# A change to a kernel

A Trainium2 kernel in raw Bass. Each change is traced through the code before it is run; then its result is given, and at the end why.

## The inputs

From the reference program:

~~~python
D_MODEL = 2048
BATCH = 1
SEQ = 256
DEPTH = 1
DEC_BATCH = 8
DEC_SEQ = 1
PAST_LEN = 256
PAGE_SIZE = 128
RWKV_HEADS = 16
RWKV_HEAD_DIM = 64
D_RWKV = RWKV_HEADS * RWKV_HEAD_DIM
D_DECAY_LORA = 64
D_ICLR_LORA = 64
D_GATE_LORA = 160
D_RWKV_PROJ = 3 * D_RWKV + D_DECAY_LORA + D_ICLR_LORA + D_GATE_LORA
RWKV_LN_EPS = 64e-5
ATT_HEAD_DIM = 64
ATT_GROUPS = ((128, 1), (512, 4), (2048, 16))
HEADS_PER_GROUP = 4
ATT_HEADS = HEADS_PER_GROUP * len(ATT_GROUPS)
D_ATT = ATT_HEADS * ATT_HEAD_DIM
ROPE_THETA = 10000.0
D_FF = 5632
N_IN = D_RWKV_PROJ + 3 * D_ATT + 2 * D_MODEL
NORM_EPS = 1e-6
NEG_INF = -1e30
kernel_name = "hybrid_rwkv7_dilated_attn_macaron_step"
~~~

The reference program's inputs, by name, type and shape:

~~~text
x_prompt: float32 [1, 256, 2048]
x_sample: float32 [8, 1, 2048]
state_rwkv_shift: float32 [1, 8, 3360]
state_rwkv_wkv: float32 [1, 8, 16, 64, 64]
cache_att_w128: float32 [1, 8, 128, 2, 4, 64]
cache_att_w512: float32 [1, 8, 256, 2, 4, 64]
cache_att_w2048: float32 [1, 8, 256, 2, 4, 64]
ffn1_norm: float32 [1, 2048]
ffn1_w_in: float32 [1, 2048, 11264]
ffn1_w_out: float32 [1, 5632, 2048]
mix_norm: float32 [1, 2048]
w_in: float32 [1, 2048, 9760]
b_gate: float32 [1, 4096]
rwkv_mu: float32 [1, 3360]
rwkv_w0: float32 [1, 1024]
rwkv_w2: float32 [1, 64, 1024]
rwkv_a0: float32 [1, 1024]
rwkv_a2: float32 [1, 64, 1024]
rwkv_g2: float32 [1, 160, 1024]
rwkv_k_k: float32 [1, 1024]
rwkv_k_a: float32 [1, 1024]
rwkv_r_k: float32 [1, 16, 64]
rwkv_ln_w: float32 [1, 1024]
rwkv_ln_b: float32 [1, 1024]
w_branch_rwkv: float32 [1, 1024, 2048]
attn_q_norm: float32 [1, 64]
attn_k_norm: float32 [1, 64]
w_branch_attn: float32 [1, 768, 2048]
w_out: float32 [1, 2048, 2048]
ffn2_norm: float32 [1, 2048]
ffn2_w_in: float32 [1, 2048, 11264]
ffn2_w_out: float32 [1, 5632, 2048]
~~~

## The kernel

This version passes the check below. Parts that the changes do not touch are left out, as marked.

~~~python
from contextlib import ExitStack
import numpy as np
import concourse.bass as bass
from concourse import mybir
F32 = mybir.dt.float32
F32R = mybir.dt.float32r
ACT = mybir.ActivationFunctionType
ALU = mybir.AluOpType
AX = mybir.AxisListType
P = 128
SEQ, DEC = 256, 8
T = SEQ + DEC
# ... lines 13 to 18 left out
HEADS, HD = 16, 64
D_RW = HEADS * HD
# ... lines 21 to 23 left out
A_HEADS, HPG = 12, 4
D_AT = A_HEADS * HD
AT = D_AT // P
GROUPS = ((128, 1), (512, 4), (2048, 16))
# ... lines 28 to 33 stand in the diff
SST_TILE = 24
SBUF_LO, MIX_AT = 16512, 131136
EPS = 1e-6
LN_EPS = 64e-5
DECAY = float(np.exp(-0.5))
SCALE = HD ** -0.5
# ... lines 40 to 49 left out
for f in (1, 2):
    part = []
    for q, kt in enumerate(FFN_PARTS):
        part += [(f"ffn{f}_in{q}", 2 * kt, DT), (f"ffn{f}_out{q}", DT, kt)]
    PHASES += part if f == 2 else part + [
        ("lora", 3, DT), ("qkv", 3 * AT, DT), ("rkv", 3 * RT, DT), ("gates", 2 * DT, DT),
        ("bb", DT, AT), ("ba", DT, RT), ("out", DT, DT)]
# ... lines 57 to 65 left out
def constants():
# ... lines 67 to 69 left out
    c["blocks"] = np.kron(np.eye(2), np.ones((HD, HD)))
# ... lines 71 to 98 left out
        for q0, keys in ((0, P), (P, SEQ)):
# ... lines 100 to 104 left out
CAT, at = {}, 0
# ... lines 106 to 112 left out
PAR, at = {}, 0
# ... lines 114 to 117 left out
KEYS = (P, C, C // 4)
KOFF = (0, P, P + C)
NKEYS = sum(KEYS)
ROWS = 32 * (HPG - 1) + DEC
SOFF = [at + g for g, at in enumerate(KOFF)]
# ... lines 123 to 141 left out
def build(nc, ins, outs, side, xs):
    with ExitStack() as ctx:
        at_free, at_mix, tile = [SBUF_LO], MIX_AT, 4 * T
        def put(name, at, shape, dt=F32):
            return nc.alloc_sbuf_tensor_at(name, [P] + shape, dt, offset=at)
        def sb(name, shape, dt=F32):
            at = at_free[0]
            at_free[0] = at + -(-4 * int(np.prod(shape[1:])) // 32) * 32
            return put(name, at, shape[1:], dt)
# ... lines 151 to 155 left out
        at_x = at_free[0]
# ... lines 157 to 184 left out
        def split_hi(u, i, n):
# ... lines 186 to 188 left out
            act.activation(whi[:, u % RING, 0:n], raw[:, u % RING, 0:n], ACT.Copy).then_inc(hi_done, 1)
# ... lines 190 to 199 left out
        def products(name, n, i, parts, before=None, quarters=(0, 1, 2, 3)):
# ... lines 201 to 206 left out
            for q in quarters:
# ... lines 208 to 210 left out
                for c in range(h // 2, h) if q % 2 else range(h // 2):
                    bank, k, kt, xhi, xlo = tiles[q // 2 * h + c]
# ... lines 213 to 217 left out
                    mm = pe.matmul(bank[:, 0:T], lo, xhi[:, k], start=False, stop=(k == kt - 1))
                if q % 2:
                    mm.then_inc(half_done, 1)
# ... lines 221 to 232 left out
        def h_act(r, n, i=0):
            m = n + BODY * i
            act.activation(hhi[:, m], x[:, m], ACT.Copy, scale=gained(r, n, i)).then_inc(hhi_done, 1)
# ... lines 236 to 245 left out
        def x_squares_dve():
            for q in range(1, 4):
                dve.wait_ge(xsq_done, q + 1)
                dve.tensor_tensor(sq[:, 0:4], sq[:, 0:4], sq[:, 4 * q:4 * q + 4], ALU.add)
                dve.drain()
            dve.tensor_tensor(sq[:, 0:2], sq[:, 0:2], sq[:, 2:4], ALU.add)
            dve.drain()
            dve.tensor_tensor(acc, sq[:, 0], sq[:, 1], ALU.add).then_inc(xsum_done, 1)
        def squares(gp, r):
            for n in range(DT):
# ... lines 256 to 260 left out
                else:
# ... lines 262 to 265 left out
                    gp.tensor_tensor(acc, acc, sqt, ALU.add).then_inc(ssum_done, 1)
# ... lines 267 to 274 left out
        def root_act(r):
            act.wait_ge(ss_done, r + 1)
            act.activation(rstd[:], banks[7][:, 0:T], ACT.Sqrt, scale=1.0 / D, bias=eps[:, 0:1]).then_inc(root_done, 1)
        def rstd_dve(r):
            dve.wait_ge(root_done, r + 1)
            dve.reciprocal(rstd[:], rstd[:])
            dve.drain()
# ... lines 282 to 323 left out
        def ffn_dve(f, r):
            for q in range(len(FFN_PARTS)):
# ... lines 326 to 328 left out
                def hidden(n, i):
# ... lines 330 to 336 left out
                    elif n == 0 and r == 0:
                        x_squares_dve()
                def leave(n, i):
# ... lines 340 to 344 left out
                    else:
                        dve.wait_ge(silu_done, pairs + j + 1 + 2 * i)
                        dve.tensor_tensor(silu[:, slot], silu[:, slot], rstd[:], ALU.mult)
                        dve.drain()
                        block_done(dve, name, n, i)
                        dve.tensor_tensor(prod[:, slot], silu[:, slot], result(name, n)[:, 0:T], ALU.mult).then_inc(evac, 1)
                        dve.drain()
                        dve.tensor_copy(mhi[:, m], prod[:, slot])
                        dve.drain()
                        dve.tensor_tensor(mlo[:, m], prod[:, slot], mhi[:, m].bitcast(F32), ALU.subtract).then_inc(mid_done, 1)
                def add(n, i):
# ... lines 356 to 358 left out
                    dve.scalar_tensor_tensor(x[:, m], result(out, n)[:, 0:T], 0.5, x[:, m], ALU.mult,
                                             ALU.add).then_inc(evac, 1)
                    if last:
                        dve.drain()
                        h_dve(r + 1, n, i)
                walk(dve, name, hidden, BODY if first else 0)
                walk(dve, out, add)
        cst = sb("cst", [P, COS0])
        par = sb("par", [P, NPAR])
        stg = sb("stg", [P, 2, T])
        last = sb("last", [P, 3 * RT + 3, DEC + 1])
        nka = sb("nka", [P, RT])
# ... lines 371 to 378 stand in the diff
        iclr = rkv[:, 3 * RT:]
        kkey = put("kkey", at_mix + 32 * tile, [RT, T])
        wlog = put("wlog", at_mix + 40 * tile, [RT, T])
        lora = put("lora", at_mix + 48 * tile, [3, T])
        at_d = at_mix + 51 * tile
        qkv = put("qkv", at_d, [3 * AT, T])
        ob = qkv[:, 0:AT]
        cossin = put("cossin", at_d + 31296, [2, T])
        qn = put("qn", at_d + 33408, [4, T])
        w2a2 = put("w2a2", at_d + 37632, [D_RW])
        qs = put("qs", at_d + 41728, [2, T])
        kca = put("kca", at_x, [DEC, 2 * NSCORE])
        vca = [put("vca0", at_mix + 8 * tile, [DEC // 2, 3, HPG * HD]), put("vca1", at_d + 19008, [DEC // 2, 3, HPG * HD])]
        qd = put("qd", at_x + 13504, [AT, DEC * DEC])
        pd = put("pd", at_x, [3, HPG, 32])
        vrow = put("vrow", at_x + 3072, [3, P])[0:ROWS]
        ss = put("ss", at_d + 34464, [NSCORE])[0:ROWS]
        smx = put("smx", at_d + 37856, [3])[0:ROWS]
        kvs = put("kvs", at_d + 37888, [AT, SEQ])[0:DEC]
# ... lines 398 to 407 stand in the diff
        ab, ak = mat("ab", at_d, 2 * C), mat("ak", at_d + 4096, 2 * C)
        tm, qm, state = mat("tm", at_d + 8192), mat("qm", at_d + 10240), mat("state", at_d + 12288)
        vt, bt, kt_ = mat("vt", at_d + 14336), mat("bt", at_d + 16384), mat("kt", at_d + 18432)
        m1 = mat("m1", at_d + 20480)
        zm = [mat("zm0", at_mix + 40 * tile), mat("zm1", at_mix + 40 * tile + 2048)]
        w1, um = mat("w1", at_mix + 40 * tile + 4096), mat("um", at_mix + 40 * tile + 6144)
        sst = put("sst", at_d + 25600, [PAIRS, DEC, HD])
        wdec = put("wdec", at_d + 44032, [PAIRS, DEC])
        st = put("st", at_d + 41984, [DEC, HD])
        gates = put("gates", at_d, [2 * DT, T])
        oah = put("oah", at_d + 33792, [RT, T], F32R)
        oal = put("oal", at_mix + 32 * tile, [RT, T], F32R)
        g2a, g2b = put("g2a", at_x + 12672, [D_RW]), put("g2b", at_mix + 40 * tile, [D_RW])
        gn = put("gn", at_mix + 40 * tile + 4096, [2, T])
        mghi, mglo = put("mghi", at_mix, [DT, T], F32R), put("mglo", at_mix + DT * tile, [DT, T], F32R)
        mg = put("mg", at_d + 42240, [2, T])
        def cc(name, lo=0, n=None):
            at, width = CAT[name]
            return cst[:, at + lo:at + (width if n is None else lo + n)]
        def bcast(ap2, n):
            return ap2.unsqueeze(2).to_broadcast([P, ap2.shape[1], n])
        def over(ap2, a):
            return ap2.unsqueeze(1).to_broadcast([P, a, ap2.shape[1]])
# ... lines 431 to 433 left out
        A4 = banks[AUX:AUX + 4]
        def half(p):
            return slice(HD * p, HD * p + HD)
        def by_head(bank):
            return bank[:].rearrange("p (j n) -> p j n", n=C)
# ... lines 439 to 450 left out
        score_pe, score_out, max_done, exp_done, sum_done, prob_done, prob_pe, prob_out, value_pe, value_out, ob_done = map(sem, (
            "score_pe", "score_out", "max_done", "exp_done", "sum_done", "prob_done", "prob_pe", "prob_out", "value_pe", "value_out",
            "ob_done"))
        kk_sq, kk_ss, kk_root, kk_done, cum_done, decay_done, prep, ob_high = map(sem, (
            "kk_sq", "kk_ss", "kk_root", "kk_done", "cum_done", "decay_done", "prep", "ob_high"))
# ... lines 456 to 477 left out
        def mix_pool(gp):
# ... lines 479 to 491 left out
            for q in range(4):
                evicted(gp, *(("lora", 0), ("lora", 1), ("lora", 2), ("qkv", 0))[q])
                gp.dma_start(xs[:, 4 * q:4 * q + 4], x[:, 4 * q:4 * q + 4]).then_inc(x_out, 16)
            gp.wait_ge(x_out, 64)
            for q in range(4):
                evicted(gp, "qkv", 2 + 2 * q)
                gp.dma_start(kca[:, 2 * q:2 * q + 2], ins["kcache"][:, 2 * q:2 * q + 2]).then_inc(cache_in, 16)
            for h in range(2):
                evicted(gp, "qkv", 10 + 2 * h)
# ... lines 501 to 503 left out
            gp.wait_ge(q_add, 2 * AT)
            evicted(gp, "qkv", 3 * AT - 1)
            gp.dma_start(outs["pkv"], qkv[:, AT:3 * AT, 0:SEQ]).then_inc(pkv_out, 16)
            gp.wait_ge(u_act, 1)
            for g in range(3):
                gp.dma_start(outs[f"skv{g}"][:, KOUT[g] - 1].rearrange("b (s f) -> b s f", s=2), kvs[:, g::3]
                             ).then_inc(kvs_out, 16)
            gp.wait_ge(kvs_out, 48)
# ... lines 512 to 518 stand in the diff
                gp.dma_start(sst[:, 2 * q:2 * q + 2], ins["swkv"][:, 2 * q:2 * q + 2]).then_inc(sst_in[q], 16)
            gp.wait_ge(shift_v, 3 * RT + 3)
            gp.dma_start(outs["last"], last[:]).then_inc(mixst, 16)
            for n in range(SPILL):
# ... lines 523 to 546 left out
        def act_shift(m, dst, mu):
            act.wait_ge(evac, BANKS + m[0] + 1)
            act.activation(last[:, mu], pst[:, m[1] % 2, SEQ - 1:T], ACT.Copy)
            act.activation(dst, pst[:, m[1] % 2], ACT.Copy, scale=nmu[:, mu:mu + 1]).then_inc(shift_a, 1)
        def mix_act():
# ... lines 552 to 557 left out
            for n in range(3 * AT):
                hi("qkv", n, 0)
                if n == 0:
                    act.wait_ge(shift_v, 3)
                    act.activation(lora[0:HD, 0], lora[0:HD, 0], ACT.Tanh)
                    act.activation(lora[:, 1:3], lora[:, 1:3], ACT.Sigmoid).then_inc(lora_act, 1)
                if 2 <= n <= 5:
                    for k in range(4 * (n - 2), 4 * (n - 1)):
                        act.wait_ge(lora_pe, k + 1)
                        dst, bias = (wlog, "w0") if k % 2 == 0 else (iclr, "a0")
                        act.activation(dst[:, k // 2], A4[k % 4][:, 0:T], ACT.Sigmoid, bias=pp(bias, k // 2, 1)
                                       ).then_inc(lora_out, 1)
                if 4 <= n < 4 + 2 * AT:
                    t = n - 4
                    evicted(act, "qkv", t)
                    if t >= 4:
                        act.wait_ge(q_nrm, t - 3)
                    act.activation(qn[:, t % 4], qkv[:, t], ACT.Square).then_inc(q_sq, 1)
                hi("qkv", n, 1)
                if n >= 6:
                    q_sqrt(n - 6)
            for m in range(3 * RT):
                hi("rkv", m, 0)
                if 3 <= m < 3 + RT:
# ... lines 582 to 588 stand in the diff
                if 2 <= m < 2 + RT:
                    t = m - 2
                    act.wait_ge(shift_v, 3 + t + 1)
                    act.activation(kkey[:, t], K_[:, t], ACT.Square, scale=pp("kk", t, 1)).then_inc(kk_sq, 1)
                    if t >= 3:
# ... lines 594 to 600 stand in the diff
                    act.wait_ge(q_add, 2 * AT)
                    for g in range(3):
                        ins_ = act.activation(new_keys(g), qkv[:, AT + 2 * g:AT + 2 * g + 2, SEQ:T], ACT.Copy)
                    ins_.then_inc(key_in, 1)
                    act.wait_ge(u_pe, 1)
                    for q in range(3):
                        ins_ = act.activation(kvs[:, 2 * q:2 * q + 2], A4[1 + q][0:DEC, :].rearrange("b (t p) -> b t p", p=SEQ),
                                              ACT.Copy)
                    ins_.then_inc(u_act, 1)
                elif m == 4:
                    act.wait_ge(u_vec, 2)
                    act.activation(ss, A4[1][0:ROWS, 0:NSCORE], ACT.Exp, scale=SCALE, bias=smx[:, 1:2], accum_out=smx[:, 2:3])
                    act.drain()
                    act.sem_inc(u_act, 1)
                elif m == 5:
                    act.wait_ge(u_pe, 3)
                    act.activation(vrow, A4[2][0:ROWS, 0:3 * P].rearrange("p (g n) -> p g n", n=P), ACT.Copy)
                    for g, nk in enumerate(KEYS):
                        for p in range(2):
                            ins_ = act.activation(
                                pd[0:nk, g, :, 4 * p:4 * p + 28:9],
                                A4[1][0:nk, g * P:g * P + P].rearrange("p (c n) -> p c n", n=32)[:, :, 4 * p:4 * p + 4], ACT.Copy)
                    ins_.then_inc(u_act, 1)
                elif m == 8:
                    act.wait_ge(vtok_pe, 1)
                    for q in range(3):
# ... lines 627 to 637 stand in the diff
                    act.activation(obh[:], ob, ACT.Copy).then_inc(ob_high, 1)
                if m == 11:
                    act.activation(wdec[:], wlog[:, :, SEQ:T], ACT.Exp, scale=-DECAY)
                if m in SUMS_AT:
# ... lines 642 to 647 left out
            for c in range(NCH):
# ... lines 649 to 651 left out
                act.activation(vt[:], by_head(A4[2]), ACT.Copy)
                act.activation(bt[:], by_head(A4[3]), ACT.Copy).then_inc(vb_out, 1)
                hi("gates", b, 1)
                for lv in range(1, 6):
                    act.wait_ge(m1_pe, 5 * c + lv)
                    act.activation(m1[:], by_head(A4[0]), ACT.Copy).then_inc(m1_out, 1)
                    hi("gates", b + (1 + lv) // 2, (1 + lv) % 2)
                    if lv == 1:
                        act.wait_ge(kt_pe, c + 1)
                        act.activation(kt_[:], by_head(A4[3]), ACT.Copy).then_inc(kt_out, 1)
                act.wait_ge(w1_pe, c + 1)
                act.activation(w1[:], by_head(A4[2]), ACT.Copy).then_inc(w1_out, 1)
                act.wait_ge(um_pe, c + 1)
                act.activation(um[:], by_head(A4[0]), ACT.Copy).then_inc(um_out, 1)
                hi("gates", b + 3, 1)
            for f in range(TAIL):
# ... lines 668 to 675 left out
                if 1 <= f <= RT:
                    act.wait_ge(var_pe, f)
                    act.activation(gn[:, (f - 1) % 2], A4[1][:, 0:T], ACT.Sqrt, bias=eps[:, 1:2]).then_inc(std_done, 1)
                if 2 <= f <= 1 + RT:
                    t = f - 2
                    act.wait_ge(aff_in, t + 1)
                    act.activation(kkey[:, t], kkey[:, t], ACT.Identity, scale=pp("lnw", t, 1), bias=pp("lnb", t, 1)
# ... lines 683 to 689 left out
            def opened(m):
                act.activation(gates[:, m], gates[:, m], ACT.Sigmoid,
                               bias=par[:, bass.ds(PAR["bg"][0] + m, 1)]).then_inc(gate_done, 1)
            def high(m, slot):
                act.wait_ge(mg_done, m + 1)
                act.activation(mghi[:, m], mg[:, slot], ACT.Copy).then_inc(mg_high, 1)
# ... lines 696 to 707 left out
            walk(act, "out", residual)
        def rkv_shift(m):
            mu = (m + RT) if m < RT else (m - RT if m < 2 * RT else m)
            act_shift((FIRST["rkv"] + m, m), rkv[:, m], mu)
# ... lines 712 to 743 stand in the diff
        def mixed(k, n, dst, mu):
            res = pst[:, n % 2]
            dve.wait_ge(shift_a, k)
            dve.scalar_tensor_tensor(dst[:, 1:SEQ], res[:, 0:SEQ - 1], pp("mu", mu, 1), dst[:, 1:SEQ], ALU.mult, ALU.add)
            dve.scalar_tensor_tensor(dst[:, SEQ:T], shiftt[:, mu], pp("mu", mu, 1), dst[:, SEQ:T], ALU.mult, ALU.add
# ... lines 749 to 752 left out
        def mix_dve():
            dve.wait_ge(par_in, 32)
            dve.tensor_scalar(nmu[:], pp("mu"), -1.0, 1.0, ALU.mult, ALU.add)
            dve.tensor_scalar(nka[:], pp("ka"), -1.0, 1.0, ALU.mult, ALU.add).then_inc(pre_done, 1)
            for n in range(3):
# ... lines 758 to 761 left out
                if n == 2:
                    for bank in (1, 2):
                        dve.memset(A4[bank][:, T:], 0.0)
                    dve.drain()
                mixed(n + 1, n, lora[:, n], 3 * RT + n)
            dve.wait_ge(rope_in, 16)
            for n in range(3 * AT):
                lo("qkv", n, 0)
# ... lines 770 to 773 left out
                lo("qkv", n, 1)
# ... lines 775 to 779 left out
            for m in range(3 * RT):
                lo("rkv", m, 0)
                if m == 0:
                    qkv_out(3 * AT - 1)
                else:
                    out_of_psum("rkv", m - 1)
                if m < 2:
                    rotated(2 * AT - 2 + m)
                if m == 0:
                    dve.memset(qd[:], 0.0)
                    dve.drain()
                    for p in range(2):
                        ins_ = dve.tensor_copy(
# ... lines 793 to 802 stand in the diff
                    removal_key(REMOVAL_AT[m])
                lo("rkv", m, 1)
                if m:
                    rkv_mixed(m - 1)
                if m in SUMS_AT:
                    decays(SUMS_AT[m])
                if m == 3:
                    dve.wait_ge(u_pe, 2)
                    dve.tensor_reduce(smx[:, 0:1], A4[1][0:ROWS, 0:NSCORE], AX.X, ALU.max)
                    dve.drain()
                    dve.tensor_scalar(smx[:, 1:2], smx[:, 0:1], -SCALE, None, ALU.mult).then_inc(u_vec, 1)
                    dve.memset(pd[:], 0.0)
                elif m == 4:
                    dve.wait_ge(u_act, 2)
                    dve.reciprocal(smx[:, 2:3], smx[:, 2:3])
                    dve.drain()
                    dve.tensor_scalar(ss, ss, smx[:, 2:3], None, ALU.mult).then_inc(u_vec, 1)
                elif m == 6:
                    dve.wait_ge(u_pe, 4)
                    for g in range(3):
                        new = SOFF[g] + KEYS[g]
                        ins_ = dve.scalar_tensor_tensor(vrow[:, g], vrow[:, g], ss[:, new:new + 1],
                                                        A4[1][0:ROWS, g * P:g * P + P], ALU.mult, ALU.add)
                    ins_.then_inc(u_vec, 1)
                elif m == 7:
                    dve.wait_ge(u_pe, 5)
                    for p in range(2):
                        ins_ = dve.tensor_copy(
# ... lines 831 to 839 stand in the diff
            for n in range(SPILL0):
                lo("gates", n, 0)
                if n == 0:
                    out_of_psum("rkv", 3 * RT - 1)
# ... lines 844 to 878 left out
            def merge_a(n, i):
# ... lines 880 to 886 left out
                dve.drain()
                dve.tensor_tensor(mg[:, n % 2], gates[:, m], gates[:, DT + m], ALU.add).then_inc(mg_done, 1)
# ... lines 889 to 894 left out
            def add(n, i):
# ... lines 896 to 898 left out
                dve.tensor_tensor(x[:, m], x[:, m], result("out", n)[:, 0:T], ALU.add).then_inc(evac, 1)
                dve.drain()
# ... lines 901 to 905 left out
        def qkv_out(n):
            block_done(dve, "qkv", n, 0)
            dve.tensor_tensor(qkv[:, n], result("qkv", n)[:, 0:T], rstd[:], ALU.mult).then_inc(evac, 1)
        def q_normed(t):
            dve.wait_ge(q_root, t + 1)
            dve.reciprocal(qn[:, t % 4], qn[:, t % 4])
            dve.drain()
            dve.scalar_tensor_tensor(qkv[:, t], qkv[:, t], pp("qn" if t < AT else "kn"), qn[:, t % 4], ALU.mult, ALU.mult
                                     ).then_inc(q_nrm, 1)
        def rotated(t):
            dve.wait_ge(q_rot, t + 1)
            dve.tensor_tensor(qs[:, t % 2], cossin[:, 1], A4[2 + t % 2][:, 0:T], ALU.mult).then_inc(q_sin, 1)
            dve.tensor_tensor(qkv[:, t], qkv[:, t], cossin[:, 0], ALU.mult)
            dve.drain()
            dve.tensor_tensor(qkv[:, t], qkv[:, t], qs[:, t % 2], ALU.add).then_inc(q_add, 1)
        def removal_key(t):
            r = kkey[:, t]
            dve.drain()
            dve.wait_ge(kk_root, t + 1)
            dve.tensor_scalar(r, r, 1e-12, None, ALU.max)
            dve.drain()
            dve.reciprocal(r, r)
            dve.drain()
            dve.scalar_tensor_tensor(r, K_[:, t], pp("kk", t, 1), r, ALU.mult, ALU.mult)
            dve.drain()
            dve.tensor_tensor(K_[:, t], K_[:, t], fk[:, t % 3], ALU.mult).then_inc(kk_done, 1)
            dve.tensor_tensor(iclr[:, t], iclr[:, t], r, ALU.mult)
        def decays(t):
            if t == 0:
                dve.memset(fall[:, :, 0:1], 1.0)
            dve.drain()
            dve.tensor_tensor_scan(cum[:], cc("carry"), wlog[:, t], 0.0, ALU.mult, ALU.add).then_inc(cum_done, 1)
        def decayed(t):
            dve.wait_ge(decay_done, t + 1)
            chunks = lambda buf: buf[:, t, 0:SEQ].rearrange("p (c n) -> p c n", n=C)
            dve.scalar_tensor_tensor(chunks(kkey), chunks(kkey), -1.0, fall[:, :, 0:C], ALU.mult, ALU.mult)
            dve.tensor_tensor(chunks(R_), chunks(R_), fall[:, :, 1:], ALU.mult)
            dve.tensor_copy(pend[:, t], fall[:, :, C])
            dve.drain()
# ... lines 945 to 964 stand in the diff
            dve.tensor_tensor(stg[:, n % 2], result("gates", n)[:, 0:T], rstd[:], ALU.mult).then_inc(evac, 1)
        def to_gates(n):
            if n == SST_TILE:
                dve.wait_ge(swkv_out, 16)
            block_done(dve, "gates", n, 0)
            dve.tensor_tensor(gates[:, n], result("gates", n)[:, 0:T], rstd[:], ALU.mult).then_inc(evac, 1)
        def zm_of(lv):
            dve.tensor_tensor(zm[lv % 2][:], ab[:, :, 0:C], over(cc(f"join{lv}"), PAIRS), ALU.mult)
        def chunk_dve(c):
            b = SPILL0 + 4 * c
            cols = slice(c * C, c * C + C)
            dve.wait_ge(tq_pe, c + 1)
            dve.tensor_tensor(tm[:], by_head(A4[2]), over(cc("join0t"), PAIRS), ALU.mult)
            dve.tensor_tensor(qm[:], by_head(A4[3]), over(cc("join0"), PAIRS), ALU.mult).then_inc(tq_out, 1)
            dve.wait_ge(aa_pe, c + 1)
            dve.tensor_tensor(ab[:, :, 0:C], by_head(A4[0]), over(cc("causal", 0, C), PAIRS), ALU.mult)
            dve.tensor_tensor(ak[:, :, 0:C], by_head(A4[1]), over(cc("causal", 0, C), PAIRS), ALU.mult).then_inc(aa_out, 1)
            dve.drain()
            zm_of(1)
            dve.tensor_tensor(tm[:], tm[:], over(cc("ident64"), PAIRS), ALU.add).then_inc(tm_done, 1)
            dve.tensor_tensor(qm[:], qm[:], over(cc("ident64"), PAIRS), ALU.add).then_inc(qm_done, 1)
# ... lines 986 to 990 left out
            dve.tensor_tensor(ab[:, :, C:], by_head(A4[0]), over(cc("causal", C, C), PAIRS), ALU.mult)
            dve.tensor_tensor(ak[:, :, C:], by_head(A4[1]), over(cc("causal", C, C), PAIRS), ALU.mult).then_inc(ar_out, 1)
# ... lines 993 to 996 left out
            for lv in range(1, 6):
                if lv == 3:
                    sample_v(2 * c)
                elif lv in (2, 4):
                    sample_u(2 * c + (lv - 2) // 2)
                dve.wait_ge(add_pe, 5 * c + lv)
                if lv < 5:
                    dve.tensor_tensor(tm[:], tm[:], by_head(A4[2]), ALU.add).then_inc(tm_done, 1)
                dve.tensor_tensor(qm[:], qm[:], by_head(A4[1]), ALU.add).then_inc(qm_done, 1)
# ... lines 1006 to 1023 left out
            dve.tensor_tensor(state[:], state[:], by_head(A4[2]), ALU.add).then_inc(st_out, 1)
            dve.drain()
            if c == NCH - 1:
                dve.tensor_tensor(state[:], state[:], bcast(pend[:, :, c], C), ALU.mult).then_inc(state_done, 1)
        def sample_read(j, bank):
            dve.wait_ge(sy_pe, j + 1)
            dve.tensor_copy(kkey[:, j, SEQ:T], A4[bank][:, 0:DEC]).then_inc(sy_out, 1)
        def sample_u(j):
            dve.drain()
# ... lines 1033 to 1036 left out
            dve.drain()
            dve.tensor_tensor(sst[:, j], sst[:, j], st[:], ALU.subtract)
        def sample_v(j):
            dve.drain()
# ... lines 1041 to 1043 left out
            dve.drain()
            dve.tensor_tensor(sst[:, j], sst[:, j], st[:], ALU.add).then_inc(pair_done, 1)
# ... lines 1046 to 1053 left out
        def normed(t):
            dve.wait_ge(std_done, t + 1)
            dve.reciprocal(gn[:, t % 2], gn[:, t % 2])
            dve.drain()
            dve.tensor_tensor(kkey[:, t], kkey[:, t], gn[:, t % 2], ALU.mult).then_inc(aff_in, 1)
        def gated_out(t):
            dve.wait_ge(aff_done, t + 1)
            dve.tensor_tensor(kkey[:, t], kkey[:, t], V_[:, t], ALU.add)
            dve.drain()
            dve.wait_ge(g_pe, t + 1)
            dve.tensor_tensor(kkey[:, t], kkey[:, t], A4[3][:, 0:T], ALU.mult).then_inc(g_out, 1)
            dve.drain()
# ... lines 1066 to 1068 left out
            dve.drain()
            dve.tensor_tensor(oal[:, t], kkey[:, t], oah[:, t].bitcast(F32), ALU.subtract).then_inc(oa_done, 1)
        def stream(name, hi, lo, before=None):
            walk(pe, name, lambda n, i: products(name, n, i, [(result(name, n), KT_OF[FIRST[name]], hi, lo)],
                                                 before if n == 0 else None))
        def head(j, p, bank, lhs, rhs, frm=0, to=0, first=None, last=None):
# ... lines 1075 to 1085 left out
        def ident(j, p):
# ... lines 1087 to 1089 left out
        def mix_pe():
# ... lines 1091 to 1094 left out
            for n in range(3 * AT):
                block_pe("qkv", n, (0, 1))
# ... lines 1097 to 1100 left out
                block_pe("qkv", n, (2, 3))
                if 2 <= n <= 4:
                    low_rank(n - 1)
                if 5 <= n < 5 + 2 * AT:
# ... lines 1105 to 1109 left out
                    pe.matmul(A4[t % 2][:, 0:T], cc("blocks"), qn[:, t % 4], start=True, stop=True).then_inc(q_ss, 1)
                if n >= 7:
                    rotate(n - 7)
            for m in range(3 * RT):
                block_pe("rkv", m, (0, 1))
                if m == 0:
                    rotate(2 * AT - 1)
                elif m == 2:
                    new_rows()
                elif m == 3:
                    sample_scores()
                elif m == 4:
                    new_values()
                elif m == 5:
                    sample_columns()
                elif m == 6:
                    sample_values()
                elif m == 7:
# ... lines 1128 to 1140 stand in the diff
                    pe.wait_ge(kk_sq, t + 1)
                    if t == 0:
                        pe.wait_ge(q_root, 2 * AT)
                    elif KK_FREE[t]:
                        pe.wait_ge(kk_root, KK_FREE[t])
                    pe.matmul(A4[KK_BANK[t]][:, 0:T], cc("blocks"), kkey[:, t], start=True, stop=True).then_inc(kk_ss, 1)
# ... lines 1147 to 1150 left out
            for f in range(TAIL):
# ... lines 1152 to 1157 left out
                elif f == 2:
                    pe.wait_ge(late_in, 32)
                if f < RT:
                    if f:
                        pe.wait_ge(cen_done, f)
                    pe.matmul(A4[0][:, 0:T], cc("blocks64"), kkey[:, f], start=True, stop=True).then_inc(mean_pe, 1)
# ... lines 1164 to 1166 left out
                    pe.matmul(A4[2][:, 0:T], cc("blocks"), R_[:, f], start=True, stop=True).then_inc(bonus_pe, 1)
                if 1 <= f <= RT:
# ... lines 1169 to 1171 left out
                    pe.matmul(A4[1][:, 0:T], cc("blocks64"), gn[:, (f - 1) % 2], start=True, stop=True).then_inc(var_pe, 1)
                if 2 <= f <= 1 + RT:
# ... lines 1174 to 1176 left out
                    col = slice(t * P, t * P + P)
                    pe.matmul(A4[3][:, 0:T], g2a[:, col], lora[:, 1], start=True, stop=False)
                    pe.matmul(A4[3][:, 0:T], g2b[:, col], lora[:, 2], start=False, stop=True).then_inc(g_pe, 1)
# ... lines 1180 to 1194 left out
        def rotate(t):
# ... lines 1196 to 1198 left out
            pe.matmul(A4[2 + t % 2][:, 0:T], cc("rot"), qkv[:, t], start=True, stop=True).then_inc(q_rot, 1)
        def new_rows():
            pe.wait_ge(q_add, 2 * AT)
            evicted(pe, "qkv", 3 * AT - 1)
            pe.wait_ge(q_root, 2 * AT)
            for t in range(2 * AT):
                mm = pe.transpose(A4[1 + t // 4][0:DEC, t % 4 * P:t % 4 * P + P], qkv[:, AT + t, SEQ:T], cc("ident"))
            mm.then_inc(u_pe, 1)
        def sample_scores():
# ... lines 1208 to 1210 left out
            for g in range(3):
                n = KEYS[g] + 1
                for low in range(4):
                    for c in range(4):
                        j, b = 2 * g + c // 2, 4 * (c % 2) + low
                        at = 2 * SOFF[g] + c // 2 * n
                        mm = pe.matmul(A4[1][32 * c:32 * c + DEC, SOFF[g]:SOFF[g] + n], qd[:, j, b * DEC:(b + 1) * DEC],
                                       kca[:, b, at:at + n], start=(g == 0 and low == 0), stop=(g == 2 and low == 3))
            mm.then_inc(u_pe, 1)
        def new_values():
            for g in range(3):
                for c in range(4):
                    pe.matmul(A4[2][32 * c:32 * c + DEC, g * P:g * P + P], cc("half_of", c % 2 * DEC, DEC)[0:DEC],
                              kvs[:, 3 + g, c // 2 * P:c // 2 * P + P], start=(g == 0), stop=(g == 2))
        def sample_columns():
            pe.wait_ge(u_vec, 3)
            for g in range(3):
                mm = pe.transpose(A4[1][0:KEYS[g], g * P:g * P + ROWS], ss[:, SOFF[g]:SOFF[g] + KEYS[g]],
                                  cc("ident")[0:ROWS, 0:ROWS])
            mm.then_inc(u_pe, 1)
        def sample_values():
            pe.wait_ge(u_act, 3)
            for g, nk in enumerate(KEYS):
                for low in range(4):
                    for c in range(4):
                        q, b = c // 2, 4 * (c % 2) + low
                        mm = pe.matmul(A4[1][32 * c:32 * c + DEC, g * P:g * P + P], pd[0:nk, g, c, low * DEC:(low + 1) * DEC],
                                       vca[b // 4][0:nk, b % 4, g, q * P:q * P + P],
                                       start=(g == 0 and low == 0), stop=(g == 2 and low == 3))
            mm.then_inc(u_pe, 1)
        def sample_back():
            pe.wait_ge(u_vec, 4)
            for g in range(3):
                mm = pe.transpose(A4[1][:, g * P:g * P + ROWS], vrow[:, g], cc("ident")[0:ROWS, 0:ROWS])
            mm.then_inc(u_pe, 1)
        def value_rows():
            pe.wait_ge(u_vec, 5)
            for q in range(2):
                for t in range(AT):
# ... lines 1250 to 1297 stand in the diff
            per_head((2, a_, b_), (3, b_, a_, 0, 1))[1].then_inc(tq_pe, 1)
            if c:
                pe.wait_ge(um_out, c)
                pe.wait_ge(y_out, c)
# ... lines 1302 to 1306 left out
            per_head((0, b_, r_), (2, v_, ident, 0, 1))
            ar, tr = per_head((1, k_, r_, 0, 1), (3, b_, ident))
# ... lines 1309 to 1311 left out
            for lv in range(1, 6):
# ... lines 1313 to 1322 left out
                elif lv == 1:
                    per_head(m1_of)[0].then_inc(m1_pe, 1)
                elif lv == 2:
# ... lines 1326 to 1332 left out
                elif lv == 3:
# ... lines 1334 to 1354 left out
                else:
                    pe.wait_ge(state_done, c + 1)
                    add, w = per_head(add_q, (2, a_, part(state), 0, 1, False, True))
                    add.then_inc(add_pe, 1)
# ... lines 1359 to 1363 left out
                elif lv == 1:
                    per_head((3, k_, ident, 0, 1))[0].then_inc(kt_pe, 1)
# ... lines 1366 to 1384 left out
        def read(j, bank, col=0):
# ... lines 1386 to 1549 left out
~~~

## The check

Each version is built for the chip and then run in the instruction-level simulator with its race detector on. The run must end, and the outputs must be finite and agree with the reference within bounds. A version can fail by a data race, a semaphore race, a deadlock, NaN or inf, wrong values, a read of memory that it has not written, or a refusal by the build. The simulator fills memory that was never written with NaN and refuses most reads of bytes that still belong to an earlier tile.

## Change 1, to the kernel above

~~~diff
--- before.py
+++ after.py
@@ -28,6 +28,7 @@
 PAST = 256
 C = 64
 NCH = SEQ // C
+ROUNDS = 3
 SPILL0 = 2
 SPILL = SPILL0 + 4 * NCH
 TAIL = 2 * (D // P) - SPILL
@@ -371,8 +372,8 @@
         nmu = sb("nmu", [P, 3 * RT + 3])
         shiftt = sb("shiftt", [P, 3 * RT + 3, DEC])
         pend = sb("pend", [P, PAIRS, NCH])
-        mx, nmx = sb("mx", [P, 2]), sb("nmx", [P, 2])
-        ls, rl = sb("ls", [P, 2]), sb("rl", [P, 2])
+        mx, nmx = sb("mx", [P, HPG]), sb("nmx", [P, HPG])
+        ls, rl = sb("ls", [P, HPG]), sb("rl", [P, HPG])
         assert at_free[0] <= at_mix
         rkv = put("rkv", at_mix, [4 * RT, T])
         K_, R_, V_ = rkv[:, 0:RT], rkv[:, RT:2 * RT], rkv[:, 2 * RT:3 * RT]
@@ -398,10 +399,10 @@
         fk = put("fk", at_d + 31296, [3, T])
         cum, grow = put("cum", at_x + 12672, [T]), put("grow", at_x + 12672 + tile, [SEQ])
         fall = put("fall", at_x + 12672 + 2 * tile, [NCH, C + 1])
-        sc = put("sc", at_d + 19008, [3, P + SEQ])
-        vtok = put("vtok", at_d + 23616, [2, D_AT])
+        sc = put("sc", at_d + 19008, [3 * HPG, P])
+        vtok = put("vtok", at_d + 25152, [2, D_AT])
         amask = put("amask", at_d + 34464, [3, P + SEQ])
-        pt = put("pt", at_d + 39072, [3, P + SEQ])
+        pt = put("pt", at_x, [3 * HPG, P])
         obh = put("obh", at_x, [AT, T], F32R)
         obl = put("obl", at_x + 6 * tile, [AT, T], F32R)
         mat = lambda name, at, w=C: put(name, at, [PAIRS, w])
@@ -512,7 +513,7 @@
             gp.wait_ge(u_vec, 4)
             gp.dma_start(amask[:], ins["consts"][:, MASK0:].rearrange("p (g n) -> p g n", g=3)).then_inc(amask_in, 16)
             gp.wait_ge(kk_done, RT)
-            gp.wait_ge(value_pe, HPG)
+            gp.wait_ge(value_pe, ROUNDS)
             for q in range(4):
                 if q:
                     gp.wait_ge(half_done, 2 * (FIRST["rkv"] + 3 * RT - 1) + 1 + q)
@@ -582,7 +583,7 @@
                     t = m - 3
                     act.wait_ge(kk_ss, t + 1)
                     act.activation(kkey[:, t], A4[KK_BANK[t]][:, 0:T], ACT.Sqrt).then_inc(kk_root, 1)
-                if 11 <= m <= 20 and m % 3 == 2:
+                if 11 <= m <= 17 and m % 3 == 2:
                     exp_act(m // 3 - 3)
                 if m:
                     rkv_shift(m - 1)
@@ -594,7 +595,7 @@
                         act.wait_ge(kk_done, t - 2)
                     act.activation(fk[:, t % 3], iclr[:, t], ACT.Identity, scale=pp("ka", t, 1), bias=nka[:, t:t + 1])
                 hi("rkv", m, 1)
-                if 11 <= m <= 20 and m % 3 == 2:
+                if 11 <= m <= 17 and m % 3 == 2:
                     scaled(m // 3 - 3)
                 if m == 2:
                     act.wait_ge(cache_in, 160)
@@ -627,11 +628,11 @@
                         ins_ = act.activation(vtok[:].rearrange("p q n -> p (q n)")[:, 512 * q:512 * q + 512], A4[1 + q][:],
                                               ACT.Copy)
                     ins_.then_inc(vtok_done, 1)
-                for hh in range(HPG):
-                    if m == 12 + 3 * hh:
-                        probs_act(hh)
-                    elif m == 14 + 3 * hh:
-                        values_act(hh)
+                for rnd in range(ROUNDS):
+                    if m == 12 + 3 * rnd:
+                        probs_act(rnd)
+                    elif m == 14 + 3 * rnd:
+                        values_act(rnd)
                 if m == 3 * RT - 1:
                     act.wait_ge(u_vec, 5)
                     act.drain()
@@ -712,32 +713,39 @@
         def q_sqrt(t):
             act.wait_ge(q_ss, t + 1)
             act.activation(qn[:, t % 4], A4[t % 2][:, 0:T], ACT.Sqrt, scale=1.0 / HD, bias=eps[:, 0:1]).then_inc(q_root, 1)
-        def exp_act(hh):
-            act.wait_ge(max_done, hh + 1)
-            act.activation(sc[:, :, 0:P], sc[:, :, 0:P], ACT.Exp, bias=nmx[:, 0:1], accum_out=ls[:, 0:1])
-            act.activation(sc[:, :, P:], sc[:, :, P:], ACT.Exp, bias=nmx[:, 1:2], accum_out=ls[:, 1:2])
+        def heads_of(rnd):
+            return (2 * rnd, 2 * rnd + 1) if rnd < 2 else range(HPG)
+        def by_row(rnd):
+            return sc[:].rearrange("p i n -> p (i n)").rearrange("p (h n) -> p h n", h=len(heads_of(rnd)))
+        def exp_act(rnd):
+            act.wait_ge(max_done, rnd + 1)
+            for i in range(len(heads_of(rnd))):
+                act.activation(by_row(rnd)[:, i], by_row(rnd)[:, i], ACT.Exp, bias=nmx[:, i:i + 1], accum_out=ls[:, i:i + 1])
             act.drain()
             act.sem_inc(exp_done, 1)
-        def scaled(hh):
-            act.wait_ge(sum_done, hh + 1)
-            act.activation(sc[:, :, 0:P], sc[:, :, 0:P], ACT.Copy, scale=rl[:, 0:1])
-            act.activation(sc[:, :, P:], sc[:, :, P:], ACT.Copy, scale=rl[:, 1:2]).then_inc(prob_done, 1)
+        def scaled(rnd):
+            act.wait_ge(sum_done, rnd + 1)
+            for i in range(len(heads_of(rnd))):
+                ins_ = act.activation(by_row(rnd)[:, i], by_row(rnd)[:, i], ACT.Copy, scale=rl[:, i:i + 1])
+            ins_.then_inc(prob_done, 1)
         def decay_act(t):
             act.wait_ge(cum_done, t + 1)
             act.activation(fall[:, :, 1:], cum[:, 0:SEQ].rearrange("p (c n) -> p c n", n=C), ACT.Exp, scale=-DECAY)
             act.activation(grow[:], cum[:, 0:SEQ], ACT.Exp, scale=DECAY).then_inc(decay_done, 1)
-        def probs_act(hh):
-            act.wait_ge(prob_pe, hh + 1)
-            for g in range(3):
-                ins_ = act.activation(pt[:, g], A4[g][:, 0:P + SEQ], ACT.Copy)
+        def probs_act(rnd):
+            act.wait_ge(prob_pe, rnd + 1)
+            for q in range(3):
+                ins_ = act.activation(pt[:, 4 * q:4 * q + 4], A4[q][:].rearrange("p (i n) -> p i n", n=P), ACT.Copy)
             ins_.then_inc(prob_out, 1)
-        def values_act(hh):
-            act.wait_ge(value_pe, hh + 1)
-            for g in range(3):
-                j, p = divmod(g * HPG + hh, 2)
-                bank, col = ((3, 0), (3, SEQ), (0, 0))[g]
-                ins_ = act.activation(ob[half(p), j, 0:SEQ], A4[bank][half(p), col:col + SEQ], ACT.Copy)
-            ins_.then_inc(value_out, 1)
+        def values_act(rnd):
+            act.wait_ge(value_pe, rnd + 1)
+            if rnd < 2:
+                act.activation(ob[:, rnd::2, P:SEQ], A4[3][:, 0:3 * P].rearrange("p (i n) -> p i n", n=P), ACT.Copy
+                               ).then_inc(value_out, 1)
+            else:
+                act.activation(ob[:, 0:4, 0:P], A4[3][:].rearrange("p (i n) -> p i n", n=P), ACT.Copy)
+                act.activation(ob[:, 4:6, 0:P], A4[0][:, 0:2 * P].rearrange("p (i n) -> p i n", n=P), ACT.Copy
+                               ).then_inc(value_out, 1)
         def out_of_psum(name, n):
             block_done(dve, name, n, 0)
             dve.tensor_tensor(pst[:, n % 2], result(name, n)[:, 0:T], rstd[:], ALU.mult).then_inc(evac, 1)
@@ -793,10 +801,11 @@
                             qd[half(p)].rearrange("p j (h n) -> p j h n", n=32)[:, :, :, 4 * p:4 * p + 28:9],
                             qkv[half(p), 0:AT, SEQ:T].rearrange("p j (h l) -> p j h l", l=4))
                     ins_.then_inc(u_vec, 1)
-                for hh in range(HPG):
-                    if m == 11 + 3 * hh:
-                        dve.wait_ge(exp_done, hh + 1)
-                        dve.reciprocal(rl[:], ls[:]).then_inc(sum_done, 1)
+                for rnd in range(ROUNDS):
+                    if m == 11 + 3 * rnd:
+                        n = len(heads_of(rnd))
+                        dve.wait_ge(exp_done, rnd + 1)
+                        dve.reciprocal(rl[:, 0:n], ls[:, 0:n]).then_inc(sum_done, 1)
                 if m in DECAYED_AT:
                     decayed(DECAYED_AT[m])
                 if m in REMOVAL_AT:
@@ -831,9 +840,9 @@
                             ob[half(p), :, SEQ:T].rearrange("p j (h l) -> p j h l", l=4),
                             A4[1][half(p), 0:3 * P].rearrange("p (j h n) -> p j h n", h=2, n=32)[:, :, :, 4 * p:4 * p + 4])
                     ins_.then_inc(u_vec, 1)
-                for hh in range(HPG):
-                    if m == 10 + 3 * hh:
-                        masked(hh)
+                for rnd in range(ROUNDS):
+                    if m == 10 + 3 * rnd:
+                        masked(rnd)
                 if m == 3 * RT - 1:
                     dve.wait_ge(ob_high, 1)
                     dve.tensor_tensor(obl[:], ob, obh[:].bitcast(F32), ALU.subtract).then_inc(ob_done, 1)
@@ -945,20 +954,26 @@
             both = rkv[:, t::3 * RT, 0:SEQ]
             dve.tensor_tensor(both, both, grow[:].unsqueeze(1).to_broadcast([P, 2, SEQ]), ALU.mult
                               ).then_inc(prep, 1)
-        def masked(hh):
+        def masked(rnd):
+            n = len(heads_of(rnd))
+            keys = slice(P, P + SEQ) if rnd < 2 else slice(0, P)
             dve.wait_ge(amask_in, 16)
-            dve.wait_ge(score_pe, hh + 1)
-            dve.scalar_tensor_tensor(sc[:, :, 0:P], A4[0][:, 0:3 * P].rearrange("p (g n) -> p g n", g=3), SCALE,
-                                     amask[:, :, 0:P], ALU.mult, ALU.add)
-            dve.scalar_tensor_tensor(sc[:, 0:2, P:], A4[1][:].rearrange("p (g n) -> p g n", g=2), SCALE,
-                                     amask[:, 0:2, P:], ALU.mult, ALU.add)
-            dve.scalar_tensor_tensor(sc[:, 2, P:], A4[2][:, 0:SEQ], SCALE, amask[:, 2, P:], ALU.mult, ALU.add
-                                     ).then_inc(score_out, 1)
-            dve.drain()
-            dve.tensor_reduce(mx[:, 0:1], sc[:, :, 0:P], AX.XY, ALU.max)
-            dve.tensor_reduce(mx[:, 1:2], sc[:, :, P:], AX.XY, ALU.max)
-            dve.drain()
-            dve.tensor_scalar(nmx[:], mx[:], -1.0, None, ALU.mult).then_inc(max_done, 1)
+            dve.wait_ge(score_pe, rnd + 1)
+            for i in range(n):
+                row = by_row(rnd)[:, i].rearrange("p (g n) -> p g n", g=3)
+                if rnd < 2:
+                    dve.scalar_tensor_tensor(row[:, 0:2], A4[2 * i][:].rearrange("p (g n) -> p g n", g=2), SCALE,
+                                             amask[:, 0:2, keys], ALU.mult, ALU.add)
+                    ins_ = dve.scalar_tensor_tensor(row[:, 2], A4[2 * i + 1][:, 0:SEQ], SCALE, amask[:, 2, keys],
+                                                    ALU.mult, ALU.add)
+                else:
+                    ins_ = dve.scalar_tensor_tensor(row, A4[i % 2 * 2 + i // 2][:, 0:3 * P].rearrange("p (g n) -> p g n", g=3),
+                                                    SCALE, amask[:, :, keys], ALU.mult, ALU.add)
+            ins_.then_inc(score_out, 1)
+            dve.drain()
+            dve.tensor_reduce(mx[:, 0:n], by_row(rnd), AX.X, ALU.max)
+            dve.drain()
+            dve.tensor_scalar(nmx[:, 0:n], mx[:, 0:n], -1.0, None, ALU.mult).then_inc(max_done, 1)
         def to_spill(n):
             block_done(dve, "gates", n, 0)
             dve.wait_ge(stg_free, n + 1)
@@ -1128,13 +1143,13 @@
                     sample_back()
                 elif m == 8:
                     value_rows()
-                for hh in range(HPG):
-                    if m == 10 + 3 * hh:
-                        scores(hh)
-                    elif m == 12 + 3 * hh:
-                        probs(hh)
-                    elif m == 14 + 3 * hh:
-                        values(hh)
+                for rnd in range(ROUNDS):
+                    if m == 10 + 3 * rnd:
+                        scores(rnd)
+                    elif m == 12 + 3 * rnd:
+                        probs(rnd)
+                    elif m == 14 + 3 * rnd:
+                        values(rnd)
                 block_pe("rkv", m, (2, 3))
                 if 2 <= m < 2 + RT:
                     t = m - 2
@@ -1250,48 +1265,56 @@
                     bank, col = divmod((q * AT + t) * P, 512)
                     mm = pe.transpose(A4[1 + bank][:, col:col + P], qkv[:, 2 * AT + t, q * P:q * P + P], cc("ident"))
             mm.then_inc(vtok_pe, 1)
-        def scores(hh):
-            if hh == 0:
+        def scores(rnd):
+            if rnd == 0:
                 pe.wait_ge(vtok_done, 1)
                 pe.wait_ge(kk_root, RT)
             else:
-                pe.wait_ge(prob_out, hh)
-                if hh > 1:
-                    pe.wait_ge(value_out, hh - 1)
-            heads = [divmod(g * HPG + hh, 2) for g in range(3)]
-            for g, (j, p) in enumerate(heads):
-                pe.matmul(A4[0][:, g * P:g * P + P], qkv[half(p), j, 0:P], qkv[half(p), AT + j, 0:P], start=True, stop=True)
-            for g, (j, p) in enumerate(heads):
-                mm = pe.matmul(A4[1 + g // 2][:, g % 2 * SEQ:g % 2 * SEQ + SEQ], qkv[half(p), j, P:SEQ],
-                               qkv[half(p), AT + j, 0:SEQ], start=True, stop=True)
+                pe.wait_ge(prob_out, rnd)
+                if rnd > 1:
+                    pe.wait_ge(value_out, rnd - 1)
+            heads, queries = heads_of(rnd), slice(P, SEQ) if rnd < 2 else slice(0, P)
+            nk = SEQ if rnd < 2 else P
+            for i in range(len(heads) // 2):
+                for g in range(3):
+                    for p in range(2):
+                        j = (g * HPG + heads[2 * i]) // 2
+                        bank, col = divmod(g, 2) if rnd < 2 else (i, g)
+                        mm = pe.matmul(A4[2 * p + bank][:, col * nk:col * nk + nk], qkv[half(p), j, queries],
+                                       qkv[half(p), AT + j, 0:nk], start=True, stop=True)
             mm.then_inc(score_pe, 1)
-        def probs(hh):
-            pe.wait_ge(prob_done, hh + 1)
-            if hh:
-                pe.wait_ge(value_out, hh)
-            for g in range(3):
-                for k in range(3):
-                    mm = pe.transpose(A4[g][:, k * P:k * P + P], sc[:, g, k * P:k * P + P], cc("ident"))
+        def probs(rnd):
+            pe.wait_ge(prob_done, rnd + 1)
+            for k in range(3 * HPG):
+                mm = pe.transpose(A4[k // 4][:, k % 4 * P:k % 4 * P + P], sc[:, k], cc("ident"))
             mm.then_inc(prob_pe, 1)
-        def values(hh):
-            pe.wait_ge(prob_out, hh + 1)
-            if hh + 1 < HPG:
-                pe.wait_ge(score_out, hh + 2)
-            for g in range(3):
-                j, p = divmod(g * HPG + hh, 2)
-                bank, col = ((3, 0), (3, SEQ), (0, 0))[g]
-                v = slice(j * P + HD * p, j * P + HD * p + HD)
-                pe.matmul(A4[bank][half(p), col:col + P], vtok[:, 0, v], pt[:, g, 0:P], start=True, stop=True)
-                later = A4[bank][half(p), col + P:col + SEQ]
-                pe.matmul(later, vtok[:, 0, v], pt[:, g, P:SEQ], start=True, stop=False)
-                mm = pe.matmul(later, vtok[:, 1, v], pt[:, g, SEQ:], start=False, stop=True)
+        def values(rnd):
+            pe.wait_ge(prob_out, rnd + 1)
+            if rnd < 2:
+                pe.wait_ge(score_out, rnd + 2)
+            else:
+                pe.wait_ge(value_out, rnd)
+            def columns(j, p):
+                return slice(j * P + HD * p, j * P + HD * p + HD)
+            if rnd < 2:
+                for g in range(3):
+                    for k in range(2):
+                        for p in range(2):
+                            mm = pe.matmul(A4[3][half(p), g * P:g * P + P], vtok[:, k, columns(2 * g + rnd, p)],
+                                           pt[:, (3 * p + g) * 2 + k], start=(k == 0), stop=(k == 1))
+            else:
+                for j in range(AT):
+                    bank, col = divmod(j * P, 512)
+                    for p in range(2):
+                        mm = pe.matmul(A4[(3, 0)[bank]][half(p), col:col + P], vtok[:, 0, columns(j, p)],
+                                       pt[:, (j % 2 * 2 + p) * 3 + j // 2], start=True, stop=True)
             mm.then_inc(value_pe, 1)
         def chunk_pe(c):
             b = SPILL0 + 4 * c
             at = c * C
             a_, r_, b_, k_, v_ = (part(buf, at) for buf in (kkey, R_, iclr, K_, V_))
             pe.wait_ge(prep, RT)
-            pe.wait_ge(value_out, HPG)
+            pe.wait_ge(value_out, ROUNDS)
             if c:
                 pe.wait_ge(st_out, c)
                 pe.wait_ge(sv_out, 2 * c)
~~~

### Trace

1. Hunks in order.
 - `ROUNDS = 3` is new.
 - `mx, nmx, ls, rl` go from 2 to 4 columns.
 - `sc` becomes [12,128] at at_d+19008, `vtok` moves to at_d+25152, and `pt` becomes [12,128] at `at_x`.
 - Pool waits for `value_pe` 3.
 - ACT: `exp_act`/`scaled` at m=11,14,17; `probs_act` at 12,15,18; `values_act` at 14,17,20.
 - `exp_act`, `scaled`, `probs_act` and `values_act` are rewritten by round, with `heads_of` and `by_row` added.
 - DVE: `reciprocal` on n columns at m=11,14,17; `masked` at 10,13,16, rewritten.
 - PE: `scores` at 10,13,16, `probs` at 12,15,18, `values` at 14,17,20, rewritten; the chunk wait becomes `value_out` 3.

2. Space. In `sb`, a width of 2 costs 8 bytes and a width of 4 costs 16; both round to 32, so at_free is unchanged. `sc` is 12*128*4 = 6144, covering 19008..25152. `vtok` is 2*768*4 = 6144, covering 25152..31296, which ends where `fk` starts. `pt` covers at_x+0..6144.

3. Does `pt` land on live bytes? Printed neighbours at `at_x` are `kca` (0..13504), `pd` (0..1536), `vrow` (3072..4608), `obh` (0..6336), `obl` (from 6336) and `cum` (from 12672). PE reads `kca` at m=3, `pd` at m=6 and `vrow` at m=7. The first `pt` write is `probs_act(0)` at m=12, after `act.wait_ge(vtok_pe, 1)`, whose transposes follow all those PE reads. DVE's `vrow` write is behind `u_vec` 4, which PE waited for. The `x` spill DMA finished before the kcache load (`gp.wait_ge(x_out, 64)`), and ACT waits `cache_in` 160. `obh` is written at m=23; the last `pt` read is `values(2)`, and ACT waited for `value_pe` 3 at m=20. No overlap in time remains.

4. `vtok` and `sc` against `vca1` (19008..31296): PE read `vca1` at m=6, and ACT's `vtok` write waits `vtok_pe`. Against `sst` (25600..41984): Pool waits `value_pe` 3, incremented by the last `values(2)` matmul. `amask` lies there too; `masked(2)` precedes `max_done` 3, then exp, prob_done, prob_out 3, then `values(2)`, so that chain covers it. `kt_` (18432..20480) and `m1` over `sc` are written in chunks, after PE's `value_out` 3.

5. Scores layout, rnd 0. Heads (0,1), i=0: j=2g = 0,2,4, with bank, col = (0,0),(0,1),(1,0), nk=256. p=0 fills A4[0], A4[1]; p=1 fills A4[2], A4[3]. `masked` reads A4[2i] whole as g=0,1, and A4[2i+1][:,0:256] as g=2. These agree. Rnd 1: j=1,3,5. Rnd 2: i is the pair, j=2g+i, bank A4[2p+i], col g*128; `masked` reads A4[i%2*2+i//2], that is head 0→0, 1→2, 2→1, 3→3. These agree with p=head%2, pair=head//2.

6. Row tiles: K=64 at partitions 0 and 64 are different row groups that may run concurrently, and the Trainium skill's PSUM page says two row tiles must not write one bank together. Here p=0 uses only banks 0,1 and p=1 only 2,3, in all rounds. The `2 * p + bank` index closes it.

7. Softmax rows. `by_row` gives h=2, n=768=3*256, or h=4, n=384=3*128. The joint maximum over groups is kept: `tensor_reduce(mx[:, 0:n], by_row(rnd), AX.X, ...)` has output [P,h]. Masks: columns P:384 for late queries, 0:P for early ones, matching the `(0, P), (P, SEQ)` order. Each new DVE op has one PSUM input and one SBUF input. `exp_act` writes ls[:, 0:h], and the reciprocal reads exactly 0:h, so no unwritten column is read.

8. Transposed blocks. `sc[:, k]` goes to A4[k//4], column k%4*128; `pt[:, 4q:4q+4]` takes A4[q]. Rounds 0,1: block 6p+2g+k, and `values` uses `(3 * p + g) * 2 + k`, equal. Round 2: block 3*head+g; `values` uses (j%2*2+p)*3+j//2 with head=2*(j%2)+p, g=j//2, equal. Last trip j=5,p=1: 3*3+2=11, inside 12.

9. Accumulation in `values`, rounds 0,1: p=0 writes partitions 0..63, p=1 64..127. Could the second `start` wipe the first's open group? The zero region is bank × written quadrants; quadrants 0,1 and 2,3 are disjoint. A later g starts only after both k of the former g. The sums survive. These are column tiles with the full K, which may share a bank.

10. Outputs: `ob` is the storage of q. Round rnd writes tiles rnd::2, columns 128..255, whose q halves were read by `scores(rnd)`. Round 2 reads q columns 0..127 at m=16, and they are overwritten only at m=20. Tiles 0..3 come from A4[3], tiles 4,5 from A4[0][:,0:256], matching `(3, 0)[bank]`. All of columns 0..255 get written; columns 256..263 came at m=7.

11. PSUM ordering, A4[3] in particular, now used by scores.
 - `scores(0)`: prior readers are behind `vtok_done`, `kk_root` 8 and `u_vec` 5.
 - `scores(1)` at m=13: `masked(0)`'s read lies before `max_done` 1 through a drain, hence before prob_done 1, which PE waited for in `probs(0)`.
 - `values(0)` at m=14 waits `score_out` 2; the incrementing op is itself the A4[3] read.
 - `scores(2)` waits `value_out` 1.
 - `values(1)` waits `score_out` 3; i=3 reads A4[3] and increments.
 - `values(2)` waits `value_out` 2 for A4[3] and `prob_out` 3 for A4[0].

12. `probs` lost its `value_out` wait. Does it need one? It writes A4[0..2], while `values(0)` and `values(1)` write only A4[3]. `values(2)` touches A4[0], but no probs follows; chunk work waits `value_out` 3. The removal is harmless.

13. SBUF reuse across rounds. `masked(1)` overwrites `sc` after `score_pe` 2, and those matmuls follow `probs(0)` on PE; matmuls complete in program order. `probs_act(1)` overwrites `pt` after `prob_pe` 2, behind `values(0)` on PE. `ls` is rewritten by `exp_act(1)` after ACT waited `sum_done` 1; `rl` is rewritten after `exp_done` 2, incremented after a drain covering `scaled(0)`. `nmx` is rewritten after `score_pe` 2, whose PE stream waited `prob_done` 1.

14. Deadlock check at m=14: PE `values(0)` needs prob_out 1 (ACT m=12) and score_out 2 (DVE m=13). ACT exp needs max_done 2 (DVE m=13); DVE reciprocal needs exp_done 2; ACT `scaled` then `values_act(0)` follow. At m=17, `score_out` 3 comes from m=16. At m=20, `value_out` 2 comes from ACT m=17. Totals are 3 for each counter, matching the waits of Pool and chunk. Waits on these counters in left-out lines cannot be checked.

15. Weighing: no fault follows from printed lines. The riskiest new access is A4[3] shared by scores and values; `pe.wait_ge(score_out, rnd + 2)` and `pe.wait_ge(value_out, rnd - 1)` close it. The next riskiest is `pt` at `at_x`, closed by the `vtok_pe` wait. The forecast is a pass, with slight doubt over unseen lines.

Verdict before the run: it passes the check (chance of passing: 88 in 100).

### Result

The version passed the check. It also gave the right result on a Trainium2 chip.

## Why change 1 passed

A near version failed with a data race:

~~~text
PsumBankConflict: PSUM bank conflict (core 0): PE WRITE(bank4) and the earlier PE WRITE(bank4) both use PSUM bank 4, partitions 0-31, and nothing orders them: the earlier instruction is PE instruction #8049 and engine PE is only synchronized with PE instructions through #8024. PSUM collision: two Tensor Engine matmuls from different row tiles (stationary operands at SBUF partitions 0 and 64, tiling mode 64x128) write the same PSUM bank quadrant (partitions 0-127 and 0-127) without ordering. The PE array runs different row tiles of one tiling mode concurrently; on trn2 this is NRT error 1004 (PSUM_COLLISION) at 4 or more fp32 columns per matmul and silently wrong sums at 1-2 columns.
[cut]
~~~

From that version to this one:

~~~diff
--- before.py
+++ after.py
@@ -960,8 +960,14 @@
             dve.wait_ge(amask_in, 16)
             dve.wait_ge(score_pe, rnd + 1)
-            for g in range(3):
-                ins_ = dve.scalar_tensor_tensor(
-                    by_row(rnd).rearrange("p h (g n) -> p h g n", g=3)[:, :, g], A4[g][:].rearrange("p (h n) -> p h n", h=n),
-                    SCALE, over(amask[:, g, keys], n), ALU.mult, ALU.add)
+            for i in range(n):
+                row = by_row(rnd)[:, i].rearrange("p (g n) -> p g n", g=3)
+                if rnd < 2:
+                    dve.scalar_tensor_tensor(row[:, 0:2], A4[2 * i][:].rearrange("p (g n) -> p g n", g=2), SCALE,
+                                             amask[:, 0:2, keys], ALU.mult, ALU.add)
+                    ins_ = dve.scalar_tensor_tensor(row[:, 2], A4[2 * i + 1][:, 0:SEQ], SCALE, amask[:, 2, keys],
+                                                    ALU.mult, ALU.add)
+                else:
+                    ins_ = dve.scalar_tensor_tensor(row, A4[i % 2 * 2 + i // 2][:, 0:3 * P].rearrange("p (g n) -> p g n", g=3),
+                                                    SCALE, amask[:, :, keys], ALU.mult, ALU.add)
             ins_.then_inc(score_out, 1)
             dve.drain()
@@ -1266,13 +1272,15 @@
             else:
                 pe.wait_ge(prob_out, rnd)
+                if rnd > 1:
+                    pe.wait_ge(value_out, rnd - 1)
             heads, queries = heads_of(rnd), slice(P, SEQ) if rnd < 2 else slice(0, P)
             nk = SEQ if rnd < 2 else P
-            for pair in range(len(heads) // 2):
-                for k in range(6):
-                    p, g = k % 2, k % 3
-                    i = 2 * pair + p
-                    j = (g * HPG + heads[i]) // 2
-                    mm = pe.matmul(A4[g][:, i * nk:i * nk + nk], qkv[half(p), j, queries], qkv[half(p), AT + j, 0:nk],
-                                   start=True, stop=True)
+            for i in range(len(heads) // 2):
+                for g in range(3):
+                    for p in range(2):
+                        j = (g * HPG + heads[2 * i]) // 2
+                        bank, col = divmod(g, 2) if rnd < 2 else (i, g)
+                        mm = pe.matmul(A4[2 * p + bank][:, col * nk:col * nk + nk], qkv[half(p), j, queries],
+                                       qkv[half(p), AT + j, 0:nk], start=True, stop=True)
             mm.then_inc(score_pe, 1)
         def probs(rnd):
@@ -1283,5 +1291,7 @@
         def values(rnd):
             pe.wait_ge(prob_out, rnd + 1)
-            if rnd:
+            if rnd < 2:
+                pe.wait_ge(score_out, rnd + 2)
+            else:
                 pe.wait_ge(value_out, rnd)
             def columns(j, p):
~~~

The likeliest place to break was `scores`. Each round now takes heads of both parities, so its K=64 matmuls start at SBUF partitions 0 and 64, two row tiles that may run at once. The PSUM page of the Trainium skill, and the message, forbid two row tiles from writing one bank quadrant without ordering. In this version `A4[2 * p + bank]`, with `bank` 0 or 1, gives p=0 only A4[0], A4[1] and p=1 only A4[2], A4[3].

The near version wrote `A4[g]` with `p, g = k % 2, k % 3`. For g=0, k=0 has p=0 and k=3 has p=1, both into A4[0]. That fits the message: stationary operands at partitions 0 and 64, same bank. It prints no source lines, so the pair is likely.

Since scores now use A4[3], which `values` also writes, two waits were added: `pe.wait_ge(value_out, rnd - 1)` and `pe.wait_ge(score_out, rnd + 2)`. `masked` reads the new layout with `A4[2 * i]`, `A4[2 * i + 1]` and `A4[i % 2 * 2 + i // 2]`. In the original kernel `divmod(g * HPG + hh, 2)` gave every head of a round one parity, hence one row tile, with `pe.wait_ge(prob_out, hh)` between rounds.

The trace in hindsight. The forecast was right, and step 6 decided it: it raised the row-tile hazard and closed it with the bank index. Step 11 closed the A4[3] reuse that the layout brings. Step 7 is false in "Each new DVE op has one PSUM input and one SBUF input": that holds for the three `scalar_tensor_tensor` forms, while the rewritten `tensor_reduce`, `tensor_scalar` and `reciprocal` each have one SBUF input and none from PSUM. The pass settles step 14's doubt over waits in left-out lines, for this run.

To carry over. When matmuls with stationary operands at partitions 0 and 64 are batched into one round, list the PSUM bank and quadrants that each row tile writes and check that no bank quadrant takes both without ordering. If the split brings in a bank used elsewhere, check the waits in both directions.
